# A change to a kernel

A Trainium2 kernel in raw Bass. Each change is traced through the code before it is run; then its result is given, and at the end why.

## The inputs

From the reference program:

~~~python
D_MODEL = 1024
BATCH = 1
SEQ = 256
DEPTH = 2
HEAD_DIM = 64
N_HEADS = D_MODEL // HEAD_DIM
SB_HEADS = N_HEADS // 4
DIL_HEADS = N_HEADS - SB_HEADS
DIL_PATTERNS = ((128, 1), (512, 4), (2048, 16))
DIL_GROUP_HEADS = DIL_HEADS // len(DIL_PATTERNS)
OUT_WIDTH = (SB_HEADS + DIL_GROUP_HEADS) * HEAD_DIM
BLOCK = 128
N_BUCKETS = 32
MAX_DISTANCE = 2048
D_FF = 2816
RWKV_HEAD = 64
RWKV_HEADS = D_MODEL // RWKV_HEAD
D_DECAY_LORA = 64
D_AAA_LORA = 64
D_GATE_LORA = 160
NORM_EPS = 1e-6
GN_EPS = 64e-5
NEG_INF = -1e30
N_EVEN = (DEPTH + 1) // 2
N_ODD = DEPTH // 2
GRID_W = 64
CTX_LEN = 256
Q_BLOCK = 128
ROPE_THETA = 10000.0
EPS = 1e-6
N_MOD = 6
N_BRANCH = 3
CONV_DIM = 512
CONV_WIDTH = 31
MLA_HEADS = 8
MLA_Q_RANK = 384
MLA_KV_RANK = 256
MLA_NOPE = 64
MLA_ROPE = 32
MLA_V = 64
MLA_QK = MLA_NOPE + MLA_ROPE
GQA_HEADS = 8
GQA_KV_HEADS = 2
GQA_HEAD_DIM = 64
GQA_GROUP = GQA_HEADS // GQA_KV_HEADS
FFN_CONV_WIDTH = 3
MLA_SCALE = MLA_QK ** -0.5
def setup_inputs(seed=0):
    out = dict(first_inputs(seed))
    for name, value in second_inputs(seed + 1).items():
        if name != "x":
            out[name + "_2"] = value
    return out
def setup_inputs(seed=0):
    import zlib
    import numpy as np
    out = dict(_drawn_inputs(seed))
    spreads = {}
    factors = {'attn_q_norm': 7.578,
     'attn_k_norm': 7.41,
     'rw_w1': 8.0,
     'rw_w2': 8.0,
     'rw_a1': 3.104,
     'rw_a2': 3.08,
     'rw_kk': 5.546,
     'rw_lnx_g': 2.925,
     'rw_lnx_b': 8.0,
     'ctx_2': 4.494,
     'b_mod_2': 5.698,
     'g_norm1_2': 8.0,
     'g_norm2_2': 3.517,
     'b_gate_2': 8.0,
     'conv_dw_b_2': 8.0,
     'conv_ln_g_2': 8.0,
     'conv_ln_b_2': 8.0,
     'g_q_a_2': 8.0,
     'w_q_b_2': 3.815,
     'g_kv_a_2': 8.0,
     'g_mla_q_2': 8.0,
     'g_mla_k_2': 8.0,
     'g_gqa_q_2': 8.0,
     'g_gqa_k_2': 8.0,
     'ffn_dw_b_2': 8.0}
    for name, (base, spread) in spreads.items():
        noise = np.random.default_rng([zlib.crc32(name.encode()), seed]).standard_normal(out[name].shape)
        drawn = base * np.exp(spread * noise) if base else spread * noise
        out[name] = __import__('jax').numpy.asarray(drawn.astype(out[name].dtype))
    for name, factor in factors.items():
        out[name] = (out[name] * factor).astype(out[name].dtype)
    return out
~~~

## The kernel

This version passes the check below. Parts that the changes do not touch are left out, as marked.

~~~python
from contextlib import ExitStack
import concourse.bass as bass
import concourse.mybir as mybir
import numpy as np
F32 = mybir.dt.float32
F32R = mybir.dt.float32r
BF16 = mybir.dt.bfloat16
ALU = mybir.AluOpType
ACT = mybir.ActivationFunctionType
AX_X = mybir.AxisListType.X
P = 128
D = 1024
KT = D // P
S = 256
NT = S // P
HD = 64
FF = 2816
FPAIRS = FF // 256
# ... lines 19 to 27 left out
MH, NOPE, ROPE, QK = 8, 64, 32, 96
GH, GKV = 8, 2
DEPTH = 2
ROPE_COLS = 2 * P + 4 * S
FTILES = 3 * FPAIRS
MOD_GROUP = 3
MOD_GROUPS = DEPTH * 48 // MOD_GROUP
MOD_FFNS = 4
MOD_ROUNDS = MOD_GROUPS // MOD_FFNS
QUARTERS = 4
HALVES = 2
RING = 3
BLOCKS = 16
TILE = BLOCKS * P
# ... lines 42 to 47 left out
VCOL = {}
# ... lines 49 to 54 left out
CCOL = {}
# ... lines 56 to 102 left out
def rope_constants():
# ... lines 104 to 118 left out
    c[:NOPE, 2 * P:2 * P + S] = 1
    c[NOPE:QK, 2 * P:2 * P + S], c[NOPE:QK, 2 * P + S:2 * P + 2 * S] = cos, sin
    rot, cos, sin = tables(HD)
    for i in range(2):
        r = slice(i * HD, (i + 1) * HD)
# ... lines 124 to 131 stand in the diff
    def mark(self, ins):
        ins.then_inc(self.sem, 1)
# ... lines 134 to 139 left out
class Weights:
    def __init__(self, pe, ring, loaded, freed):
        self.pe, self.ring, self.loaded, self.freed, self.n = pe, ring, loaded, freed, 0
        self.pending = False
    def take(self, blocks=1):
        t, b = divmod(self.n, BLOCKS)
        if b == 0:
            self.pe.wait_ge(self.loaded[t % RING], 16 * (t // RING + 1))
            self.pending = t > 0
        self.n += blocks
        return self.ring[:, t % RING, b * P:(b + blocks) * P]
    def used(self, mm):
        if self.pending:
            mm.then_inc(self.freed, 1)
# ... lines 154 to 160 stand in the diff
        def sb(name, cols, dt=F32, parts=P):
            return ctx.enter_context(nc.sbuf_tensor(name, [parts, cols], dt))
        def sem(name):
# ... lines 164 to 170 stand in the diff
        rstd = ctx.enter_context(nc.sbuf_tensor("rstd", [P, 2, 512], F32))
        zero_row = ctx.enter_context(nc.sbuf_tensor("zero_row", [1, 512], BF16))
        arena_at = nc.sbuf_base
        arena = sb("arena", ARENA)
# ... lines 175 to 180 stand in the diff
        scratch = nc.dram_tensor("toeplitz_rows", [DIL_HEADS, 384], F32, kind="Internal")
        def V(name, i=0):
# ... lines 183 to 185 left out
        def carve(at, *shape, parts=P):
            n = int(np.prod(shape))
            v = arena[0:parts, at:at + n]
            if len(shape) == 2:
                v = v.rearrange("p (a b) -> p a b", a=shape[0])
            if len(shape) == 3:
                v = v.rearrange("p (a b c) -> p a b c", a=shape[0], b=shape[1])
            return v
# ... lines 194 to 252 left out
        cx = carve(8400, KT, S)
        mod = [vec[:, VCOL["mod"] + 96 * l:VCOL["mod"] + 96 * l + 96].rearrange("p (m c) -> p m c", c=2) for l in range(DEPTH)]
# ... lines 255 to 275 stand in the diff
        sq_g = carve(5240, 5, S)
        stds = carve(6520, 7, S)
        std_m = carve(6264, MH, S)
        prob = carve(5240, 2, 2, 512)
        pT = [carve(7288, 2 * NT, S), glu_gate]
        STREAMS = [dict(i=0, x=cx, cond=1, layer=0, slot=0, rope=False, full=True, ready="c_ready", need=0),
                   dict(i=1, x=x[:], cond=0, layer=0, slot=S, rope=True, full=True, ready="x_ready", need=6),
                   dict(i=2, x=cx, cond=1, layer=1, slot=0, rope=False, full=False, ready="c_ready", need=2),
                   dict(i=3, x=x[:], cond=0, layer=1, slot=S, rope=True, full=True, ready="x_ready", need=8)]
        NORMS = {0: 6, 1: 8, 2: 10, 3: 11}
        FULL = {0: 0, 1: 1, 3: 2}
# ... lines 287 to 293 stand in the diff
        loaded = [sem(f"tile_loaded{i}") for i in range(RING)]
        mod_in = [sem(f"mod_loaded{i}") for i in range(2)]
        NAMES = """freed const_loaded x_loaded zero_set pe_step act_step dve_step pool_step
            sq_ready ss_ready std_ready h_ready x_ready gate_ready up_ready gate_used act_ready down_done bank_done h_scaled
            mm_ready mm_evac proj_ready bias_in bias_mm bias_row bias_out bias_ready flip_ready flip_used
            v_ready v_evac qk_sq qk_ss qk_std qk_normed sb_z sb_abs sb_log sb_sp sb_cum sb_arg sb_w sb_o merged_ready
# ... lines 300 to 306 stand in the diff
        block = ctx.enter_context(nc.Block())
        @block.sync
        def _(sp):
# ... lines 310 to 312 left out
            for t in range(RING):
                sp.dma_start(ring[:, t, :], d["weights"][t]).then_inc(loaded[t], 16)
            rounds = tiles // RING
            with sp.Fori(1, rounds) as r:
                for t in range(RING):
                    sp.wait_ge(s["freed"], (r - 1) * RING + t + 1)
                    sp.dma_start(ring[:, t, :], d["weights"][bass.ds(r * RING + t, 1)].rearrange("a p n -> (a p) n"))\
                      .then_inc(loaded[t], 16)
            for t in range(rounds * RING, tiles):
                sp.wait_ge(s["freed"], t - RING + 1)
                sp.dma_start(ring[:, t % RING, :], d["weights"][t]).then_inc(loaded[t % RING], 16)
# ... lines 324 to 327 left out
        def _(pool):
            nc.gpsimd.memset(zero_row[:], 0.0).then_inc(s["zero_set"], 1)
            def ffn(n):
                t0, u0 = ffn_tiles[n], n * FTILES
                def low(t, i=0):
                    at = (t0 + t) % RING
                    pool.wait_ge(s["w_high"], 2 * (u0 + t) + 1 + 12 * i)
                    nc.gpsimd.tensor_tensor(w_parts[:, (t0 + t) % 2, 1, TILE // 2:], ring[:, at, TILE // 2:], w_parts[:, (t0 + t) % 2, 0, TILE // 2:],
                                            ALU.subtract).then_inc(s["w_low_back"], 1)
# ... lines 337 to 339 left out
                def round_of_tiles(i, last=False):
                    for half in range(2):
                        for t in range(3):
                            low(8 + 3 * half + t, i)
                        if n < MOD_FFNS and not last:
                            pool.wait_ge(s["mod_used"], n * MOD_ROUNDS + 2 * i + half + 1)
# ... lines 346 to 348 left out
                if n < MOD_FFNS:
                    if n:
                        pool.wait_ge(s["x_ready"], (0, 2, 3, 5)[n] * QUARTERS)
                    pool.dma_start(cond_rows.rearrange("p c k -> p (c k)"), d["cond"].broadcast_to((P, 2 * D))).then_inc(s["cond_in"], 16)
# ... lines 353 to 377 left out
            for c in range(NT):
                for l in range(6):
                    for b in range(NB):
# ... lines 381 to 384 left out
                        at = CCOL["levels_t"] + l * P
# ... lines 386 to 395 left out
            pool.dma_start(cx.rearrange("p k t -> p (k t)"), d["ctx"]).then_inc(s["ctx_in"], 16)
            pool.dma_start(rope, d["rope"]).then_inc(s["ctx_in"], 16)
            def gated_channels(t):
                edge = TAPS // 2
                pool.wait_ge(s["mm_evac"], t["mm"] + 11)
                link.mark(nc.gpsimd.memset(glu[:, :, 0:edge], 0.0))
# ... lines 402 to 411 stand in the diff
            mm_n = [0]
            def norm(n):
# ... lines 414 to 418 left out
            def pairs(count, kt, rhs):
                for p in range(count):
                    if mm_n[0] >= 4:
                        pe.wait_ge(s["mm_evac"], mm_n[0] - 3)
                    for m in range(2):
                        for k in range(kt):
                            mm = pe.matmul(ps[:, mm_n[0] % 4, m * S:(m + 1) * S], w.take(), rhs(k),
                                           start=(k == 0), stop=(k == kt - 1))
                            w.used(mm)
                    mm.then_inc(s["mm_ready"], 1)
                    mm_n[0] += 1
# ... lines 430 to 436 left out
            def ffn(n, h_need):
                base, t0, u0 = n * FPAIRS, ffn_tiles[n], n * FTILES
# ... lines 439 to 444 left out
                def arrived(t, i):
                    pe.wait_ge(s["w_low_front"], u0 + t + 1 + 6 * i)
                    pe.wait_ge(s["w_low_back"], u0 + t + 1 + 6 * i)
# ... lines 448 to 452 left out
                def project(t, i, bank, opening=False):
                    arrived(t, i)
                    for m in range(2):
                        for k in range(KT):
                            if t == m == 0 and k % (KT // 2) == 0:
                                pe.wait_ge(s["h_low"], HALVES * n + 2 * k // KT + 1)
# ... lines 459 to 476 left out
                project(0, 0, 0, opening=(t0 == 0)).then_inc(s["gate_ready"], 1)
                project(1, 0, 1).then_inc(s["up_ready"], 1)
                with pe.Fori(0, (FPAIRS - 1) // 2) as i:
                    for half in range(2):
                        t, j = 2 + 3 * half, 2 * i + half
                        bank = 2 * ((half + 1) % 2)
                        project(t, i, bank).then_inc(s["gate_ready"], 1)
                        project(t + 1, i, bank + 1).then_inc(s["up_ready"], 1)
# ... lines 485 to 490 left out
            def attention(h_need):
                pe.wait_ge(s["h_ready"], HALVES * h_need)
                pairs(8, KT, lambda k: h[:, k, :])
                for g in range(2):
                    for k in range(KT):
                        wv = w.take(4)
# ... lines 497 to 503 left out
                pe.wait_ge(s["mm_evac"], 8)
# ... lines 505 to 534 left out
                for i in range(SB_HEADS):
                    o = ps[(i % 2) * HD:(i % 2 + 1) * HD, 0, (i // 2) * S:(i // 2 + 1) * S]
                    pe.matmul(o, val[:, 0, i * HD:(i + 1) * HD], z_abs[:, i, 0:S], start=True, stop=False,
                              skip_group_check=True)
                    mm = pe.matmul(o[:, P:S], val[:, 1, i * HD:(i + 1) * HD], z_abs[:, i, S:SBW], start=False, stop=True,
                                   skip_group_check=True)
# ... lines 541 to 561 left out
                def weigh(j):
                    pe.wait_ge(s["dl_pt"], j + 1)
                    o = ps[(j % 2) * HD:(j % 2 + 1) * HD, 7, (j // 2) * S:(j // 2 + 1) * S]
                    for g in range(3):
                        c = S + (GROUP * g + j) * HD
                        pe.matmul(o, val[:, 0, c:c + HD], probT[:, j % 2, g, 0:S], start=(g == 0), stop=False,
                                  skip_group_check=True)
# ... lines 569 to 717 left out
            def one(widths, kt, rhs):
                pe.wait_ge(s["mm_evac"], mm_n[0] - 3)
                for m, rows in widths:
                    for k in range(kt):
                        mm = pe.matmul(ps[rows, mm_n[0] % 4, m * S:(m + 1) * S], w.take()[:, 0:rows.stop - rows.start], rhs(k),
                                       start=(k == 0), stop=(k == kt - 1))
# ... lines 724 to 754 stand in the diff
                if full:
                    for k in range(3):
                        pe.matmul(ps[:, 4, S:2 * S], C("ones"), sq[:, 2 + k, :], start=(k == 0), stop=(k == 2))
                    for b in range(2):
# ... lines 759 to 765 stand in the diff
                        one([(0, slice(0, QK)), (1, slice(0, QK))], 3, lambda k: qa[:, k, :])
                for p in range(MH // 2):
                    pe.wait_ge(s["mm_evac"], mm_n[0] - 3)
                    wk = [w.take() for _ in range(2)]
# ... lines 770 to 774 left out
                    mm.then_inc(s["mm_ready"], 1)
                    mm_n[0] += 1
                pe.wait_ge(s["mm_evac"], mm_n[0] - 2)
                for k in range(2):
                    wv = w.take(4)
                    for tt in range(NT):
                        mm = pe.matmul(ps[:, (mm_n[0] + tt) % 4, :], kva[:, k, tt * P:(tt + 1) * P], wv, start=(k == 0), stop=(k == 1))
                        w.used(mm)
# ... lines 783 to 789 stand in the diff
                    gates_at()
                    pe.wait_ge(s["mq_sq"], n + 1)
                    for b in range(4):
                        mm = pe.matmul(ps[0:QK, 4 + b, :], ones_q, flat(sq[0:QK, 2 * b:2 * b + 2, :]), start=True, stop=True)
# ... lines 794 to 804 left out
                if t["rope"]:
# ... lines 806 to 817 left out
                    gates_at()
                    pe.wait_ge(s["rot_used"], r + 2)
                    for b in range(2):
                        pe.matmul(ps[:, 4 + b, :], rot_g, flat(q_g[:, 2 * b:2 * b + 2, :]), start=True, stop=True)
# ... lines 822 to 828 stand in the diff
                base = HEADS * n
                def head(j):
                    if j < MH:
                        return q_m[0:QK, j, :], k_m[0:QK, j, 0:keys], j // 2, j % 2
# ... lines 833 to 835 left out
                def scores(j):
                    q, k, _, _ = head(j)
# ... lines 838 to 849 left out
                def weigh(j):
                    _, _, b, half = head(j)
# ... lines 852 to 867 left out
                pe.wait_ge(s["glu_in"], 4 * (n + 1))
                for k in range(4):
                    mm = pe.matmul(ps[:, 4, 0:S], C("ones"), conv[:, k, :], start=(k == 0), stop=(k == 3))
                mm.then_inc(s["glu_sum"], 1)
                pairs(4, 4, lambda k: o_m[:, k, :])
                pe.wait_ge(s["glu_sq"], n + 1)
                for k in range(4):
                    mm = pe.matmul(ps[:, 5, 0:S], C("ones"), sq[:, k, :], start=(k == 0), stop=(k == 3))
                mm.then_inc(s["glu_ss"], 1)
                pe.wait_ge(s["at_out"], 2 * n + 2)
                pairs(4, 4, lambda k: o_g[:, k, :])
                pe.wait_ge(s["glu_out"], n + 1)
# ... lines 880 to 905 left out
        def _(actv):
# ... lines 907 to 909 left out
            def norm(n, src, need):
                count = need[1]
                for p in range(QUARTERS):
                    if need[0] in (s["x_ready"], s["c_ready"]):
                        actv.wait_ge(need[0], QUARTERS * (count - 1) + p + 1)
# ... lines 915 to 919 left out
            def shift(n, l, cond, at):
                for q in range(HALVES):
                    actv.wait_ge(s["h_scaled"], HALVES * (n - 6) + q + 1)
                    for k in range(q * KT // 2, (q + 1) * KT // 2):
                        ins = a(h[:, k, :], h[:, k, :], ACT.Identity, bias=mod[l][:, at + k, cond:cond + 1])
                    ins.then_inc(s["h_ready"], 1)
            def splitter(n):
# ... lines 927 to 933 stand in the diff
                        a(w_parts[:, to, 0, cols], ring[:, at, cols], ACT.Copy).then_inc(s["w_high"], 1)
                def begin(h_need):
                    high(0)
                    for k in range(0, KT, KT // 2):
                        actv.wait_ge(s["h_ready"], HALVES * (h_need - 1) + 2 * k // KT + 1)
                        a(h_parts[:, 0, k:k + KT // 2, :], h[:, k:k + KT // 2, :], ACT.Copy).then_inc(s["h_high"], 1)
                    high(1)
                return high, begin
            def ffn(n, h_need):
                base = n * FPAIRS
                high, begin = splitter(n)
# ... lines 945 to 954 left out
                actv.wait_ge(s["cond_in"], 16 * (n + 1))
                a(cond_rows, cond_rows, ACT.Silu).then_inc(s["cond_ready"], 1)
# ... lines 957 to 961 left out
            def copy_pairs(dsts, func=ACT.Copy):
                for dst in dsts:
                    actv.wait_ge(s["mm_ready"], mm_n[0] + 1)
                    a(dst, ps[:, mm_n[0] % 4, :].rearrange("p (m t) -> p m t", m=2), func).then_inc(s["mm_evac"], 1)
                    mm_n[0] += 1
            def attention():
                copy_pairs([qk[:, 2 * p:2 * p + 2, :] for p in range(8)])
                for g in range(2):
                    actv.wait_ge(s["v_ready"], g + 1)
                    a(val[:, :, 512 * g:512 * g + 512], ps[:, 4 + 2 * g:6 + 2 * g, :], ACT.Copy).then_inc(s["v_evac"], 1)
# ... lines 972 to 981 left out
                def take_biases(banks):
                    for b in banks:
# ... lines 984 to 986 left out
                        a(bias[:, 2 * b:2 * b + 2, 0:P], rows[:, :, P:S], ACT.Copy).then_inc(s["flip_used"], 1)
# ... lines 988 to 998 left out
                for j in range(GROUP):
# ... lines 1000 to 1005 left out
                    a(probT[:, j % 2], ps[:, b:b + 3, 0:SBW], ACT.Copy).then_inc(s["dl_pt"], 1)
            def rwkv():
                mm0 = mm_n[0]
                def evac(dst, func, bias=0.0, last=True, rows=P, m=None):
                    actv.wait_ge(s["mm_ready"], mm_n[0] + 1)
# ... lines 1011 to 1013 left out
                    if last:
                        ins.then_inc(s["mm_evac"], 1)
# ... lines 1016 to 1028 left out
                for p in range(4):
                    for m in range(2):
                        actv.wait_ge(s["mm_ready"], mm_n[0] + 1)
                        ins = a(AR[:, 2 * p + m, :, 1, :], ps[:, mm_n[0] % 4, m * S:(m + 1) * S].rearrange("p (c t) -> p c t", c=NT), ACT.Copy)
                    ins.then_inc(s["mm_evac"], 1)
                    mm_n[0] += 1
                actv.wait_ge(s["mix_ready"], 6)
                for m in range(KT):
                    if m % 2 == 0:
                        actv.wait_ge(s["mm_ready"], mm_n[0] + 1)
# ... lines 1039 to 1044 left out
                    if m % 2 == 1:
                        ins.then_inc(s["mm_evac"], 1)
# ... lines 1047 to 1053 left out
                a(rw_v, ps[:, 0:4, :].rearrange("p (c b) t -> p c (b t)", c=NT), ACT.Copy).then_inc(s["rw_v_turned"], 1)
                for c in range(NT):
                    with actv.Fori(0, 6) as l:
                        for b in range(NB):
                            actv.wait_ge(s["inv_B"], 24 * c + 4 * l + b + 1)
                            a(Bs[b].rearrange("p n t -> p (n t)"), ps[:, b, :], ACT.Copy).then_inc(s["inv_Bs"], 1)
# ... lines 1060 to 1072 left out
            def conv_ffn(n):
                base, at = n * FPAIRS, (n - 4) * FPAIRS
                high, begin = splitter(n)
                def step(j, buf, i, t, tiles=3, first=False):
                    if not first:
                        actv.wait_ge(s["conv_done"], 4 * (at + j - 1))
                    for side, (need, done) in enumerate((("gate_ready", "gate_used"), ("up_ready", "up_used"))):
                        actv.wait_ge(s[need], base + j + 1)
                        a(gp[buf][:, 2 * side:2 * side + 2, 1:S + 1], ps[:, 2 * buf + side, :].rearrange("p (m t) -> p m t", m=2),
                          ACT.Copy).then_inc(s[done], 1)
                    for k in range(min(2, tiles)):
                        high(t + k, i)
                    actv.wait_ge(s["conv_done"], 4 * (at + j) + 4)
                    if not first:
                        actv.wait_ge(s["act_ready"], base + j - 1)
                    a(silu_g[:, buf, :], tc[buf][:, 0:2, :].rearrange("p m t -> p (m t)"), ACT.Silu).then_inc(s["silu_ready"], 1)
# ... lines 1089 to 1091 left out
                step(0, 0, 0, 2, first=True)
                step(1, 1, 0, 5, first=True)
                with actv.Fori(1, (FPAIRS - 1) // 2) as i:
# ... lines 1095 to 1103 stand in the diff
                        src = src.rearrange("p (m t) -> p m t", m=fold)
                    if square is not None:
                        ins = a(square, src, ACT.Square)
# ... lines 1107 to 1109 left out
                    if last:
                        ins.then_inc(s["mm_evac"], 1)
                        mm_n[0] += 1
                evac(kva, square=sq[:, 0:2, :])
# ... lines 1114 to 1119 stand in the diff
                mm_n[0] += 1
                if full:
# ... lines 1122 to 1127 stand in the diff
                mm_n[0] += 1
                if full:
                    evac(glu_gate[:, 0:2, :], ACT.Sigmoid)
                    evac(glu_gate[:, 2:4, :], ACT.Sigmoid)
                actv.wait_ge(s["in_ss"], i + 1)
# ... lines 1133 to 1137 left out
                root(stds[:, 6, :], ps[:, 7, 0:S], HD).then_inc(s["in_std"], 1)
                if full:
                    evac(glu[:, 0:2, TAPS // 2:TAPS // 2 + S])
                    evac(glu[:, 2:4, TAPS // 2:TAPS // 2 + S])
# ... lines 1142 to 1147 stand in the diff
                    evac(v_m[:, slot // P + tt, :], fold=0)
                def merge_gates(first, count):
                    for m in range(2 * first, 2 * (first + count)):
                        evac(gates[:, m, :], ACT.Sigmoid, bias=V("b_gate", 24 * l + m), cols=slice((m % 2) * S, (m % 2 + 1) * S), fold=0,
                             last=m % 2 == 1)
                std_flat, sums = std_m[0:QK].rearrange("p m t -> p (m t)"), ps[0:QK, 4:8, :].rearrange("p b t -> p (b t)")
                if full:
# ... lines 1155 to 1157 left out
                    actv.wait_ge(s["in_normed"], i + 1)
                    root(std_flat, sums, QK).then_inc(s["mq_std"], 1)
                actv.wait_ge(s["mm_evac"], mm_n[0] if not full else mm_n[0] - 2)
                a(sq[0:QK], k_m[0:QK, :, slot:slot + S], ACT.Square).then_inc(s["mk_sq"], 1)
# ... lines 1162 to 1164 left out
                else:
                    actv.wait_ge(s["in_normed"], i + 1)
                actv.wait_ge(s["mk_ss"], i + 1)
                root(std_flat, sums, QK).then_inc(s["mk_std"], 1)
                if full:
                    merge_gates(4, 8)
                    actv.wait_ge(s["glu_gated"], n + 1)
# ... lines 1172 to 1191 left out
                actv.wait_ge(s["glu_ss"], n + 1)
                root(std[:, 0, 0:S], ps[:, 5, 0:S], CONV).then_inc(s["glu_std"], 1)
                actv.wait_ge(s["glu_norm"], n + 1)
                for k in range(4):
                    ins = a(conv[:, k, :], conv[:, k, :], ACT.Silu, bias=V("conv_ln_b", 4 * l + k))
                ins.then_inc(s["glu_out"], 1)
# ... lines 1198 to 1213 left out
            ffn(3, 6)
            for t in STREAMS:
# ... lines 1216 to 1222 stand in the diff
            link = Link(dve, s["dve_step"])
            tt, ts, stt = nc.vector.tensor_tensor, nc.vector.tensor_scalar, nc.vector.scalar_tensor_tensor
            def norm(n, src, gain):
                dve.wait_ge(s["std_ready"], n + 1)
                link(nc.vector.reciprocal(rstd[:, 0, 0:S], std[:, 0, 0:S]))
                for k in range(KT):
                    ins = stt(out=h[:, k, :], in0=src[:, k, :], scalar=gain(k), in1=rstd[:, 0, 0:S], op0=ALU.mult, op1=ALU.mult)
                    if (k + 1) % (KT // 2) == 0:
                        ins.then_inc(s["h_ready"], 1)
            def splitter(n):
                t0, u0 = ffn_tiles[n], n * FTILES
                def minus(out, whole, high):
                    return stt(out=out, in0=whole, scalar=1.0, in1=high, op0=ALU.mult, op1=ALU.subtract)
                def low(t, i=0):
                    at, to = (t0 + t) % RING, (t0 + t) % 2
                    dve.wait_ge(s["w_high"], 2 * (u0 + t) + 2 + 12 * i)
                    minus(w_parts[:, to, 1, 0:TILE // 2], ring[:, at, 0:TILE // 2], w_parts[:, to, 0, 0:TILE // 2]).then_inc(s["w_low_front"], 1)
                def begin():
                    low(0)
                    for q in range(2):
                        ks = slice(q * KT // 2, (q + 1) * KT // 2)
                        dve.wait_ge(s["h_high"], 2 * n + q + 1)
                        minus(h_parts[:, 1, ks, :], h[:, ks, :], h_parts[:, 0, ks, :]).then_inc(s["h_low"], 1)
# ... lines 1246 to 1254 left out
            def ffn(n):
                base = n * FPAIRS
                low, begin, activation = splitter(n)
                def modulate_tile(i, half, q):
                    if q == 0:
                        dve.wait_ge(mod_in[half], 16 * (n * MOD_ROUNDS // 2 + i))
                    for c, into in enumerate((mod_prod[:, half, q, :], mod_w[:, half, q, :])):
                        at = MOD_GROUP * half + q
                        ins = nc.vector.tensor_tensor_reduce(into, mod_w[:, half, q, :], cond_rows[:, c, :], 1.0, 0.0, ALU.mult, ALU.add,
                                                             mod_part[:, at, c:c + 1])
                    if q == MOD_GROUP - 1:
                        ins.then_inc(s["mod_used"], 1)
# ... lines 1267 to 1280 left out
                dve.wait_ge(s["cond_ready"], n + 1)
                rounds, before = (FPAIRS - 1) // 2 - 1, link.n
                with dve.Fori(1, rounds + 1) as i:
# ... lines 1284 to 1286 left out
                    dve.wait_ge(s["mod_used"], n * MOD_ROUNDS + 2 * i)
                    at = VCOL["mod"] + 4 * MOD_GROUP * (n * MOD_ROUNDS // 2 + i - 1)
                    sums = vec[:, bass.ds(at, 4 * MOD_GROUP)]
                    tt(sums, sums, mod_part.rearrange("p m c -> p (m c)"), ALU.add).then_inc(s["mod_done"], 1)
                    dve.wait_ge(s["mod_done"], n * MOD_ROUNDS // 2 + i)
# ... lines 1292 to 1294 left out
                for b in range(4):
# ... lines 1296 to 1300 left out
                    stt(out=xb, in0=ps[:, 4 + b, :], scalar=0.5, in1=xb, op0=ALU.mult, op1=ALU.add).then_inc(s["x_ready"], 1)
# ... lines 1302 to 1310 left out
            def attention(mm0):
# ... lines 1312 to 1314 left out
                def square(p):
                    dve.wait_ge(s["mm_evac"], mm0 + 3 + p)
# ... lines 1317 to 1491 left out
            def conv_ffn(n, t):
                base, at, l = n * FPAIRS, (n - 4) * FPAIRS, t["layer"]
# ... lines 1494 to 1497 left out
                low, begin, activation = splitter(n)
# ... lines 1499 to 1544 left out
            def stream(t, mm):
                i, full, slot, l = t["i"], t["full"], t["slot"], t["layer"]
# ... lines 1547 to 1590 left out
                if t["rope"]:
# ... lines 1592 to 1594 left out
                    tt(sq[0:QK], fold(ps[0:QK, 4:8, :]), over(sin_m, QK, MH), ALU.mult).then_inc(s["rot_used"], 1)
# ... lines 1596 to 1600 left out
                    tt(sq[0:QK], fold(ps[0:QK, 4:8, :]), over(sin_m, QK, MH), ALU.mult).then_inc(s["rot_used"], 1)
# ... lines 1602 to 1616 left out
                def row_max(j):
# ... lines 1618 to 1621 left out
                    ts(nmax[:, j % 2, :], nmax[:, j % 2, :], -(QK ** -0.5 if j < MH else HD ** -0.5), None, ALU.mult).then_inc(s["at_max"], 1)
                row_max(0)
                for j in range(HEADS):
# ... lines 1625 to 1631 left out
                    if j in (MH, HEADS - 1):
                        dve.wait_ge(s["at_o"], base + (MH if j == MH else HEADS))
                        nc.vector.tensor_copy(flat(o_m if j == MH else o_g), ps[:, 6:8, :].rearrange("p b t -> p (b t)")).then_inc(s["at_out"], 1)
                dve.wait_ge(s["glu_sum"], n + 1)
# ... lines 1636 to 1638 left out
                tt(flat(sq[:, 0:4, :]), flat(conv), flat(conv), ALU.mult).then_inc(s["glu_sq"], 1)
                for at_b, b in enumerate((1, 2, 0)):
                    for p in range(4):
                        at = mm + 33 + 4 * at_b + p
                        dve.wait_ge(s["mm_ready"], at + 1)
                        g, o = flat(gates[:, 8 * b + 2 * p:8 * b + 2 * p + 2, :]), flat(branches[:, 2 * p:2 * p + 2, :])
                        if at_b == 0:
                            tt(o, ps[:, at % 4, :], g, ALU.mult).then_inc(s["mm_evac"], 1)
                            continue
                        tt(g, ps[:, at % 4, :], g, ALU.mult).then_inc(s["mm_evac"], 1)
                        dve.wait_ge(s["mm_evac"], at + 1)
# ... lines 1650 to 1652 left out
                    if at_b == 0:
                        dve.wait_ge(s["glu_std"], n + 1)
# ... lines 1655 to 1657 left out
                        ins.then_inc(s["glu_norm"], 1)
# ... lines 1659 to 1680 left out
            norm(5, x, lambda k: V("ffn_norm", 3 * KT + k))
            ffn(3)
# ... lines 1683 to 1688 stand in the diff
    kp, mp = -(-k // P) * P, -(-n // P) * P
    if (kp, mp) != (k, n):
        m = np.pad(m, ((0, kp - k), (0, mp - n)))
    b = m.reshape(kp // P, P, mp // P, P)
# ... lines 1693 to 1701 left out
def stream_blocks(a, l, full):
    cuts, at = {}, 0
    for name, width in (("value", CONV), ("gate", CONV), ("qa", QR), ("kva", KVR), ("kr", ROPE), ("gq", GH * HD), ("gk", GKV * HD),
                        ("gv", GKV * HD), ("merge", 3 * D)):
        cuts[name] = a["w_in_2"][l][:, at:at + width]
# ... lines 1707 to 1712 stand in the diff
    if not full:
        out = [blocks_of(cuts[n]) for n in ("kva", "kr", "gk", "gv")] + keys
        return out + [padding(out)]
    out = [blocks_of(cuts["kva"]), blocks_of(cuts["qa"]), blocks_of(cuts["kr"]), blocks_of(gq), blocks_of(cuts["gk"]), blocks_of(cuts["gv"]),
           blocks_of(cuts["gate"]), blocks_of(cuts["value"])]
    out += [blocks_of(q_b[:, j]) for j in range(MH)] + keys
    out += [blocks_of(m) for m in (cuts["merge"], a["w_mla_o_2"][l], go, a["w_conv_out_2"][l], a["w_out_2"][l])]
    return out + [padding(out)]
# ... lines 1721 to 1727 stand in the diff
        at_ffn()
        return ffn_blocks(a["ffn_w_gate"][l, i], a["ffn_w_up"][l, i], a["ffn_w_down"][l, i])
    out += ffn(0, 0)
    wi = a["attn_w_in"][0]
    sbq, dl = wi[:, :3 * SB_HEADS * HD], wi[:, 3 * SB_HEADS * HD:]
    nsb, ndl = SB_HEADS * HD, DIL_HEADS * HD
    out.append(blocks_of(np.concatenate([sbq[:, :2 * nsb], dl[:, :2 * ndl]], 1)))
    v = np.concatenate([sbq[:, 2 * nsb:], dl[:, 2 * ndl:]], 1)
    out += [blocks_of(v[:, :512], "k"), blocks_of(v[:, 512:], "k")]
    out.append(blocks_of(a["attn_w_out"][0]))
    out += ffn(0, 1)
    out += ffn(1, 0)
# ... lines 1740 to 1745 stand in the diff
            up = a["w_up_2"][l]
            out += ffn_blocks(up[:, FF:], up[:, :FF], a["w_down_2"][l])
# ... lines 1748 to 1754 stand in the diff
def pack_vectors(a):
    rows = {n: a[m] for n, m in (("ffn_norm", "ffn_norm"), ("mix_norm", "mix_norm"), ("rw_mix", "rw_mix"), ("w0", "rw_w0"),
# ... lines 1757 to 1767 left out
def feature_major(t):
    n, f = t.shape
    return np.ascontiguousarray(t.T.reshape(f // P, P, n).transpose(1, 0, 2).reshape(P, -1))
def kernel(**inputs):
    import concourse.bacc as bacc
    from concourse.bass_utils import run_bass_kernel_spmd
# ... lines 1774 to 1780 stand in the diff
              "ctx": feature_major(a["ctx_2"][0]), "rope": rope_constants()}
    nc = bacc.Bacc("TRN2", target_bir_lowering=False, num_devices=1)
# ... lines 1783 to 1788 stand in the diff
~~~

## The check

Each version is built for the chip and then run in the instruction-level simulator with its race detector on. The run must end, and the outputs must be finite and agree with the reference within bounds. A version can fail by a data race, a semaphore race, a deadlock, NaN or inf, wrong values, a read of memory that it has not written, or a refusal by the build. The simulator fills memory that was never written with NaN and refuses most reads of bytes that still belong to an earlier tile.

## Change 1, to the kernel above

~~~diff
--- before.py
+++ after.py
@@ -124,8 +124,10 @@
         c[r, P + i * HD:P + (i + 1) * HD] = rot
         c[r, 2 * P + 2 * S:2 * P + 3 * S], c[r, 2 * P + 3 * S:] = cos, sin
     return c
-SPLIT_AT = 19040
-ARENA = SPLIT_AT + 6 * TILE
+SPLIT_AT = 18920
+STREAM_H_AT = 29416
+ARENA = STREAM_H_AT + KT * S
+HALF = TILE // 2
 class Link:
     def __init__(self, eng, sem):
         self.eng, self.sem, self.n, self.loop = eng, sem, 0, 0
@@ -154,7 +156,7 @@
             self.pending = False
     def skip(self):
         self.n += -self.n % BLOCKS
-def build(nc, d, out, ffn_tiles):
+def build(nc, d, out, ffn_tiles, stream_tiles):
     tiles = d["weights"].shape[0]
     ctx = ExitStack()
     with ctx:
@@ -164,7 +166,9 @@
             return ctx.enter_context(nc.semaphore(name))
         ring = ctx.enter_context(nc.sbuf_tensor("ring", [P, RING, TILE], F32))
         x = ctx.enter_context(nc.sbuf_tensor("x", [P, KT, S], F32))
+        h_at = nc.sbuf_base
         h = ctx.enter_context(nc.sbuf_tensor("h", [P, KT, S], F32))
+        half_parts = ctx.enter_context(nc.sbuf_tensor("half_parts", [P, 3, 2, HALF], F32R))
         vec = sb("vec", NV)
         const = sb("const", NC)
         std = ctx.enter_context(nc.sbuf_tensor("std", [P, 2, 512], F32))
@@ -175,6 +179,8 @@
         def parts(name, at, *shape):
             return nc.alloc_sbuf_tensor_at(name, [P, *shape], F32R, offset=arena_at + 4 * at)
         act_parts = parts("act_parts", 0, 2, 2, 2 * S)
+        stream_high = parts("stream_high", STREAM_H_AT, KT, S)
+        stream_low = nc.alloc_sbuf_tensor_at("stream_low", [P, KT, S], F32R, offset=h_at)
         w_parts = parts("w_parts", SPLIT_AT, 2, 2, TILE)
         h_parts = parts("h_parts", SPLIT_AT + 4 * TILE, 2, KT, S)
         ps = ctx.enter_context(nc.psum_tensor("ps", [P, 8, 512], F32))
@@ -255,21 +261,21 @@
         gain_mod = carve(10448, KT)
         nmax = carve(10464, 2, 2)
         rden = carve(10468, 2, 2)
-        rope = carve(10592, ROPE_COLS)
+        rope = carve(10472, ROPE_COLS)
         rot_m, rot_g = rope[0:QK, 0:QK], rope[:, P:2 * P]
         cos_m, sin_m, cos_g, sin_g = [rope[:, 2 * P + S * i:2 * P + S * (i + 1)] for i in range(4)]
-        k_m = carve(11872, MH, 2 * S)
-        k_g = carve(15968, 2 * S)
-        v_m = carve(16480, 2 * NT, MH * HD)
-        v_g = carve(18528, 2 * NT, P)
-        gates = carve(19040, 24, S)
-        q_m = carve(25184, MH, S)
-        q_g = carve(27232, 4, S)
-        qa = carve(28256, 3, S)
-        kva = carve(29024, 2, S)
-        o_m = carve(29536, 4, S)
-        o_g = carve(28256, 4, S)
-        branches = carve(25184, KT, S)
+        k_m = carve(11752, MH, 2 * S)
+        k_g = carve(15848, 2 * S)
+        v_m = carve(16360, 2 * NT, MH * HD)
+        v_g = carve(18408, 2 * NT, P)
+        gates = carve(18920, 24, S)
+        q_m = carve(25064, MH, S)
+        q_g = carve(27112, 4, S)
+        qa = carve(28136, 3, S)
+        kva = carve(28904, 2, S)
+        o_m = carve(29416, 4, S)
+        o_g = carve(28136, 4, S)
+        branches = carve(25064, KT, S)
         glu = carve(2048, 4, S + TAPS - 1)
         glu_gate = carve(3192, 4, S)
         conv = carve(4216, 4, S)
@@ -287,7 +293,14 @@
         HEADS = MH + GH
         MM_STREAM, MM_KEYS = 45, 10
         mm_first = 8 + 27
+        halves_first = 0
         for t in STREAMS:
+            t["halves"] = [*range(20), *range(25, 49)] if t["full"] else [*range(5)]
+            t["half"] = halves_first
+            halves_first += len(t["halves"])
+            t["ends"] = dict(enumerate((2, 4, 6, 8, 10, 11, 12, 14, 16, 18, 20) if t["full"] else (2, 3, 4, 5)))
+            if t["full"]:
+                t["ends"].update({21 + p: 22 + 2 * p for p in range(12)})
             t["mm"] = mm_first
             mm_first += MM_STREAM if t["full"] else MM_KEYS
         NORM_OF_FFN = {4: 8, 5: 10, 6: 13}
@@ -300,7 +313,7 @@
             dl_s dl_max dl_e dl_p dl_t dl_pt dl_o out_done
             mix_ready rw_pow rw_decay rw_sq rw_ss rw_sqrt rw_rk rw_bs rw_scaled rw_turn rw_turned rwA rwA_evac am_ready inv_B inv_Bs inv_C inv_T
             rw_kr_scaled rw_v_turned gn_mean gn_normed gn_affine y_ready rw_x rw_xs rw_u rw_us rw_y rw_s rw_ys rw_s0 gn_sum gn_sq gn_ss gn_std
-            ctx_in c_ready cond_in cond_ready mod_used mod_done w_high w_low_front w_low_back h_high h_low up_used conv_done silu_ready in_sq in_ss in_std in_normed glu_gated glu_in glu_sum glu_sq glu_ss glu_std glu_norm glu_out
+            ctx_in c_ready cond_in cond_ready mod_used mod_done w_high w_low_front w_low_back h_high h_low half_high half_low half_used stream_h_high stream_h_low up_used conv_done silu_ready in_sq in_ss in_std in_normed glu_gated glu_in glu_sum glu_sq glu_ss glu_std glu_norm glu_out
             mq_sq mq_ss mq_std mq_normed mk_sq mk_ss mk_std mk_normed rot_m_done rot_used roped at_s at_max at_e at_p at_t at_pt at_o at_out""".split()
         sems = {n: sem(n) for n in NAMES}
         s = sems
@@ -402,10 +415,21 @@
                 link.mark(nc.gpsimd.memset(glu[:, :, edge + S:S + 2 * edge], 0.0))
                 link.wait()
                 nc.gpsimd.tensor_tensor(glu[:, :, edge:edge + S], glu[:, :, edge:edge + S], glu_gate, ALU.mult).then_inc(s["glu_gated"], 1)
+            def low_halves(t, which):
+                for v in which:
+                    tile, half = divmod(t["halves"][v], 2)
+                    u = t["half"] + v
+                    pool.wait_ge(s["half_high"], u + 1)
+                    nc.gpsimd.tensor_tensor(half_parts[:, u % 3, 1, :], ring[:, (stream_tiles[t["i"]] + tile) % RING, half * HALF:(half + 1) * HALF],
+                                            half_parts[:, u % 3, 0, :], ALU.subtract).then_inc(s["half_low"], 1)
             for t in STREAMS:
                 if t["full"]:
+                    low_halves(t, range(20))
                     gated_channels(t)
+                    low_halves(t, range(20, 44))
                     ffn(4 + FULL[t["i"]])
+                else:
+                    low_halves(t, range(5))
         @block.tensor
         def _(pe):
             w = Weights(pe, ring, loaded, s["freed"])
@@ -724,31 +748,59 @@
                         w.used(mm)
                 mm.then_inc(s["mm_ready"], 1)
                 mm_n[0] += 1
+            halves = [0]
+            def split_block():
+                opens = w.n % (BLOCKS // 2) == 0
+                if opens:
+                    pe.wait_ge(s["half_low"], halves[0] + 1)
+                    w.pending = w.pending or w.n % BLOCKS == 0
+                    halves[0] += 1
+                b = w.n % (BLOCKS // 2) * P
+                w.n += 1
+                high, low = [half_parts[:, (halves[0] - 1) % 3, part, b:b + P] for part in range(2)]
+                return high, low, opens
+            def three(into, pairs_of_parts, opens, start, stop):
+                for n, (stationary, moving) in enumerate(pairs_of_parts):
+                    mm = pe.matmul(into, stationary, moving, start=start and n == 0, stop=stop and n == 2, skip_group_check=True)
+                    if n == 0:
+                        w.used(mm)
+                    if n == 1 and opens:
+                        mm.then_inc(s["half_used"], 1)
+                return mm
+            def split_one(blocks):
+                pe.wait_ge(s["mm_evac"], mm_n[0] - 3)
+                for m in blocks:
+                    for k in range(KT):
+                        high, low, opens = split_block()
+                        xh, xl = stream_high[:, k, :], stream_low[:, k, :]
+                        mm = three(ps[:, mm_n[0] % 4, m * S:(m + 1) * S], ((high, xh), (high, xl), (low, xh)), opens, k == 0, k == KT - 1)
+                mm.then_inc(s["mm_ready"], 1)
+                mm_n[0] += 1
+            def split_pairs(count):
+                for _ in range(count):
+                    split_one((0, 1))
             def stream(t):
                 i, full, slot = t["i"], t["full"], t["slot"]
-                hk = lambda k: h[:, k, :]
-                allp, kr = slice(0, P), slice(NOPE, QK)
                 flat = lambda v: v.rearrange("p a b -> p (a b)")
-                pe.wait_ge(s["h_ready"], HALVES * (NORMS[i] + 1))
-                one([(0, allp), (1, allp)], KT, hk)
+                pe.wait_ge(s["stream_h_low"], HALVES * (i + 1))
+                split_one((0, 1))
                 if full:
-                    one([(0, allp), (1, allp)], KT, hk)
-                    one([(0, allp), (1, kr)], KT, hk)
-                    pairs(2, KT, hk)
+                    split_one((0, 1))
+                    split_one((0, 1))
+                    split_pairs(2)
                 else:
-                    one([(1, kr)], KT, hk)
-                one([(0, allp)], KT, hk)
+                    split_one((1,))
+                split_one((0,))
                 pe.wait_ge(s["mm_evac"], mm_n[0] - 3)
-                wv = [w.take() for _ in range(KT)]
+                wv = [split_block() for _ in range(KT)]
                 for tt in range(NT):
-                    for k in range(KT):
-                        mm = pe.matmul(ps[:, mm_n[0] % 4, tt * S:tt * S + P], h[:, k, tt * P:(tt + 1) * P], wv[k],
-                                       start=(k == 0), stop=(k == KT - 1))
-                        w.used(mm)
+                    for k, (high, low, opens) in enumerate(wv):
+                        xh, xl = [v[:, k, tt * P:(tt + 1) * P] for v in (stream_high, stream_low)]
+                        mm = three(ps[:, mm_n[0] % 4, tt * S:tt * S + P], ((xh, high), (xl, high), (xh, low)), opens and tt == 0, k == 0, k == KT - 1)
                 mm.then_inc(s["mm_ready"], 1)
                 mm_n[0] += 1
                 if full:
-                    pairs(2, KT, hk)
+                    split_pairs(2)
                 pe.wait_ge(s["in_sq"], i + 1)
                 for k in range(2):
                     mm = pe.matmul(ps[:, 4, 0:S], C("ones"), sq[:, k, :], start=(k == 0), stop=(k == 1))
@@ -759,7 +811,7 @@
                         pe.matmul(ps[:, 5 + b, :], C("head_ones"), flat(sq_g[:, 2 * b:2 * b + 2, :]), start=True, stop=True)
                 pe.matmul(ps[:, 7, 0:S], C("head_ones"), sq_g[:, 4, :], start=True, stop=True).then_inc(s["in_ss"], 1)
                 if full:
-                    pairs(2, KT, hk)
+                    split_pairs(2)
                 pe.wait_ge(s["in_normed"], i + 1)
                 if full:
                     for p in range(MH // 2):
@@ -783,7 +835,7 @@
                         if k == 1:
                             mm.then_inc(s["mm_ready"], 1)
                 mm_n[0] += 2
-                gates_at = lambda: pairs(2, KT, hk) if full else None
+                gates_at = lambda: split_pairs(2)
                 ones_q = C("ones")[0:QK, 0:QK]
                 if full:
                     n = FULL[i]
@@ -822,7 +874,7 @@
                     pe.matmul(ps[:, 6, 0:S], rot_g, k_g[:, slot:slot + S], start=True, stop=True).then_inc(s["rot_m_done"], 1)
                     gates_at()
                 else:
-                    pairs(6, KT, hk)
+                    split_pairs(6)
                 pe.wait_ge(s["roped"], n + 1)
                 pe.wait_ge(s["mm_evac"], mm_n[0])
                 keys = slot + S
@@ -927,7 +979,7 @@
                 t0 = ffn_tiles[n]
                 def high(t, i=0):
                     at, to = (t0 + t) % RING, (t0 + t) % 2
-                    actv.wait_ge(loaded[at], 16 * ((t0 + t) // RING + 1) + 32 * i)
+                    actv.wait_ge(loaded[at], 16 * ((t0 + t) // RING + 1) + 16 * (6 // RING) * i)
                     if t >= 2:
                         actv.wait_ge(s["freed"], t0 + t - 1 + 6 * i)
                     for cols in (slice(TILE // 2, TILE), slice(0, TILE // 2)):
@@ -1095,9 +1147,25 @@
                     for half in range(2):
                         step(2 * i + half, half, i, 2 + 3 * half)
                 step(FPAIRS - 1, 0, 0, FTILES - 1, tiles=1)
+            halves = [0]
+            def high_halves(t, upto):
+                while halves[0] < t["half"] + upto:
+                    u = halves[0]
+                    tile, half = divmod(t["halves"][u - t["half"]], 2)
+                    tile += stream_tiles[t["i"]]
+                    actv.wait_ge(loaded[tile % RING], 16 * (tile // RING + 1))
+                    if u >= 3:
+                        actv.wait_ge(s["half_used"], u - 1)
+                    a(half_parts[:, u % 3, 0, :], ring[:, tile % RING, half * HALF:(half + 1) * HALF], ACT.Copy).then_inc(s["half_high"], 1)
+                    halves[0] += 1
+            def ahead(t):
+                bank = mm_n[0] - t["mm"]
+                if bank in t["ends"]:
+                    high_halves(t, min(t["ends"][bank] + 2, 20 if bank <= 10 and t["full"] else len(t["halves"])))
             def stream(t):
                 i, full, slot, l = t["i"], t["full"], t["slot"], t["layer"]
                 def evac(dst, func=ACT.Copy, bias=0.0, last=True, rows=slice(0, P), cols=slice(0, 512), fold=2, square=None, squared=None):
+                    ahead(t)
                     actv.wait_ge(s["mm_ready"], mm_n[0] + 1)
                     src = ps[rows, mm_n[0] % 4, cols]
                     if fold:
@@ -1114,6 +1182,7 @@
                 if full:
                     evac(qa[:, 0:2, :], square=sq[:, 2:4, :])
                     evac(qa[:, 2, :], cols=slice(0, S), fold=0, last=False, square=sq[:, 4, :])
+                ahead(t)
                 actv.wait_ge(s["mm_ready"], mm_n[0] + 1)
                 a(k_m[NOPE:QK, :, slot:slot + S], ps[NOPE:QK, mm_n[0] % 4, S:2 * S].unsqueeze(1).broadcast_to((ROPE, MH, S)), ACT.Copy)\
                     .then_inc(s["mm_evac"], 1)
@@ -1122,6 +1191,7 @@
                     evac(q_g[:, 0:2, :], square=sq_g[:, 0:2, :])
                     evac(q_g[:, 2:4, :], square=sq_g[:, 2:4, :])
                 evac(k_g[:, slot:slot + S], cols=slice(0, S), fold=0, square=sq_g[:, 4, :], squared="in_sq")
+                ahead(t)
                 actv.wait_ge(s["mm_ready"], mm_n[0] + 1)
                 a(v_g[:, slot // P:slot // P + NT, :], ps[:, mm_n[0] % 4, :].rearrange("p (m t) -> p m t", m=2)[:, :, 0:P], ACT.Copy)\
                     .then_inc(s["mm_evac"], 1)
@@ -1142,6 +1212,8 @@
                     for p in range(MH // 2):
                         evac(q_m[0:QK, 2 * p:2 * p + 2, :], rows=slice(0, QK), square=sq[0:QK, 2 * p:2 * p + 2, :],
                              squared="mq_sq" if p == MH // 2 - 1 else None)
+                if full:
+                    high_halves(t, 22)
                 for p in range(MH // 2):
                     evac(k_m[0:NOPE, 2 * p:2 * p + 2, slot:slot + S], rows=slice(0, NOPE))
                 for tt in range(NT):
@@ -1216,7 +1288,12 @@
                 if t["i"] in (0, 1, 2):
                     actv.wait_ge(*((s["x_ready"], 6 * QUARTERS), (s["c_ready"], 2 * QUARTERS), (s["x_ready"], 8 * QUARTERS))[t["i"]])
                 norm(NORMS[t["i"]], t["x"], (s[t["ready"]], t["need"]) if t["need"] else (s["ctx_in"], 32))
+                high_halves(t, 2)
                 shift(NORMS[t["i"]], t["layer"], t["cond"], 0)
+                for q in range(HALVES):
+                    ks = slice(q * KT // 2, (q + 1) * KT // 2)
+                    actv.wait_ge(s["h_ready"], HALVES * NORMS[t["i"]] + q + 1)
+                    a(stream_high[:, ks, :], h[:, ks, :], ACT.Copy).then_inc(s["stream_h_high"], 1)
                 stream(t)
         @block.vector
         def _(dve):
@@ -1683,6 +1760,11 @@
             dve.wait_ge(s["ctx_in"], 32)
             for t in STREAMS:
                 mod_norm(NORMS[t["i"]], t["x"], "g_norm1", t["layer"], t["cond"], 0)
+                for q in range(HALVES):
+                    ks = slice(q * KT // 2, (q + 1) * KT // 2)
+                    dve.wait_ge(s["stream_h_high"], HALVES * t["i"] + q + 1)
+                    stt(out=stream_low[:, ks, :], in0=h[:, ks, :], scalar=1.0, in1=stream_high[:, ks, :], op0=ALU.mult, op1=ALU.subtract)\
+                        .then_inc(s["stream_h_low"], 1)
                 stream(t, t["mm"])
 def blocks_of(m, by="m"):
     k, n = m.shape
@@ -1707,6 +1789,7 @@
         at += width
     gq = cuts["gq"].reshape(D, GKV, 4, HD).transpose(0, 2, 1, 3).reshape(D, GH * HD)
     go = a["w_gqa_o_2"][l].reshape(GKV, 4, HD, D).transpose(1, 0, 2, 3).reshape(GH * HD, D)
+    cuts["kr"] = np.pad(cuts["kr"], ((0, 0), (NOPE, P - QK)))
     q_b = a["w_q_b_2"][l].reshape(QR, MH, QK)
     kv_b = a["w_kv_b_2"][l].reshape(KVR, MH, NOPE + HD)
     keys = [blocks_of(kv_b[:, :, :NOPE].reshape(KVR, -1)), blocks_of(kv_b[:, :, NOPE:].reshape(KVR, -1), "k")]
@@ -1721,7 +1804,7 @@
 def padding(blocks):
     return np.zeros((-sum(len(b) for b in blocks) % BLOCKS, P, P), np.float32)
 def pack_weights(a):
-    out, ffn_tiles = [], []
+    out, ffn_tiles, stream_tiles = [], [], []
     def at_ffn():
         ffn_tiles.append(sum(len(b) for b in out) // BLOCKS)
     def ffn(l, i):
@@ -1740,6 +1823,7 @@
     out += [blocks_of(a[n][0]) for n in ("rw_w1", "rw_a1", "rw_g1", "rw_w2", "rw_a2", "rw_g2", "rw_wr", "rw_wk", "rw_wv", "rw_wo")]
     out += ffn(1, 1)
     for l, full in ((0, True), (0, True), (1, False), (1, True)):
+        stream_tiles.append(sum(len(b) for b in out) // BLOCKS)
         out += stream_blocks(a, l, full)
         if full:
             at_ffn()
@@ -1748,7 +1832,7 @@
     b = np.concatenate(out)
     n = -(-len(b) // BLOCKS)
     b = np.concatenate([b, np.zeros((n * BLOCKS - len(b), P, P), np.float32)])
-    return np.ascontiguousarray(b.reshape(n, BLOCKS, P, P).transpose(0, 2, 1, 3).reshape(n, P, TILE)), ffn_tiles
+    return np.ascontiguousarray(b.reshape(n, BLOCKS, P, P).transpose(0, 2, 1, 3).reshape(n, P, TILE)), ffn_tiles, stream_tiles
 def pack_modulation(a):
     t = a["w_mod_2"].transpose(0, 2, 1).reshape(MOD_GROUPS, MOD_GROUP, P, D).transpose(0, 2, 1, 3)
     return np.ascontiguousarray(t).reshape(MOD_GROUPS, P, MOD_GROUP * D)
@@ -1774,7 +1858,7 @@
     a = {k: np.asarray(v) for k, v in inputs.items()}
     const, sbc, one_hot, dmask = constants()
     order = [GROUP * g + j for j in range(GROUP) for g in range(3)]
-    weights, ffn_tiles = pack_weights(a)
+    weights, ffn_tiles, stream_tiles = pack_weights(a)
     arrays = {"x": feature_major(a["x"][0]), "weights": weights, "vec": pack_vectors(a), "const": const,
               "rel_bias": np.ascontiguousarray(a["rel_bias"][:, order]), "one_hot": one_hot, "dmask": dmask, "sbc": sbc,
               "cond": np.concatenate([a["c_2"], a["c_ctx_2"][None]]).reshape(1, 2 * D), "mod_weights": pack_modulation(a),
@@ -1783,6 +1867,6 @@
     arrays = {f"in_{n}": v for n, v in arrays.items()}
     d = {n[3:]: nc.dram_tensor(n, v.shape, F32, kind="ExternalInput").ap() for n, v in arrays.items()}
     out = nc.dram_tensor("out", [P, KT * S], F32, kind="ExternalOutput").ap()
-    build(nc, d, out, ffn_tiles)
+    build(nc, d, out, ffn_tiles, stream_tiles)
     got = run_bass_kernel_spmd(nc, [arrays], core_ids=[0]).results[0]["out"]
     return np.ascontiguousarray(got.reshape(P, KT, S).transpose(2, 1, 0).reshape(1, S, D))
~~~

### Trace

1. Hunks in order.
- Constants: `SPLIT_AT` 19040 to 18920, `STREAM_H_AT` 29416, `ARENA` 31464 words, `HALF` 1024.
- `build` gains `stream_tiles`; `h_at` and `half_parts` [P,3,2,1024] F32R are added.
- Aliases: `stream_high` in the arena, `stream_low` over `h`.
- `rope` through `branches` move down by 120 words.
- `STREAMS` gain `halves`, `half`, `ends`; five semaphores are added.
- Pool: `low_halves`. PE: `split_block`, `three`, `split_one`, `split_pairs`; `gates_at` loses its `full` test.
- ACT: `high_halves`, `ahead`, `stream_high`; the factor 32 becomes `16 * (6 // RING)`.
- DVE: `stream_low`. Host: `kr` padded, `stream_tiles` returned.

2. Arena layout. `rope` is 10472..11752, `k_m` to 15848, `k_g` to 16360, `v_m` to 18408, `v_g` to 18920, `gates` to 25064, `q_m` to 27112, `q_g` to 28136, `qa` to 28904, `kva` to 29416. `rden` ends at 10472, so `rope` touches it without overlap. `h_parts` runs 27112..31208, inside 31464. Other carves in 10472..10592 or 18920..19040 would lie in left-out lines; the printed ones do not collide.

3. Does it fit? Printed bytes per partition: ring 24576, x 8192, h 8192, half_parts 24576, std 4096, rstd 4096, zero_row 1024, arena 125856; together 200608. The Trainium skill's SBUF page gives about 208 KiB usable, leaving about 12,200 for `vec` and `const`. `NV` and `NC` are left out, so the total cannot be formed. Growth is 25120 bytes, and this stays an open risk.

4. Do host blocks match the halves? Full: kva 16, qa 24, kr 8, gq 32, gk 8, gv 8, gate 32, value 32, which is 160 blocks or 20 halves. q_b 24 and keys 16 make halves 20..24. Merge has 192 blocks, halves 25..48, matching `[*range(20), *range(25, 49)]`. Not full: 16+8+8+8 = 40, five halves. The `kr` pad (64, 32) puts its columns at 64..95, where ACT reads `ps[NOPE:QK, ..., S:2 * S]`. `split_one((1,))` writes that half-bank for stream 2.

5. Is the bank table right? Full banks 0..10 end at 2,4,6,8,10,11,12,14,16,18,20; banks 11..14 are q, 15..18 keys, 19..20 values, 21..32 merge, with 22+2p. DVE's `mm + 33` agrees. Stream 2 has banks 0..3 ending at 2,3,4,5, then six, matching `MM_KEYS` 10.

6. Slot reuse in `half_parts`. ACT waits `half_used >= u - 1` for u of 3 or more. The increment sits on the second matmul of an opening half. For u=3, two halves have opened, so half 0's matmuls are complete: the TensorE page states that matmuls start and complete in program order. For u=43 the count 42 means half 41 has opened and half 40, the same slot, is finished. For the first half of stream 1, u=44 waits for 43. In the value projection, `opens and tt == 0` gives one increment, and the next half opens only after both `tt` trips.

7. Can the ring be overwritten while split? `split_block` waits `half_low >= halves[0] + 1`, and the first matmul of a tile increments `freed`. Pool's subtraction waited `half_high`, so both ring readers have finished the previous tile. `w.pending = w.pending or w.n % BLOCKS == 0` and `w.used(mm)` give one increment per tile. Mixed tile 12: half 24 comes through `take`, half 25 at w.n%16=8 adds no second increment. Tile 24: half 48 is split and block 8 onward uses `take` without a load wait, but ACT's `loaded` wait reaches PE through `half_high` and `half_low`.

8. Does `ahead` deadlock? At bank 0, upto is 4; u=3 needs two opened halves, and PE opens half 1 within bank 0. Bank 2 has upto 8; u=7 needs six opened, and half 5 is inside bank 2. Bank 10 is capped at 20. Tile loads: u=5 uses tile 2, whose load needs the first use of tile 0. `high_halves(t, 22)` takes halves 25 and 26, in tiles 12 and 13. Tile 13 needs `freed` for tile 11, first used at block 176, within q_b's 160..183, whose banks ACT has already evacuated. Its `half_used` need of 20 is met by bank 10. Bank 21 has upto 24; u=23 needs 22 opened, which is both halves of that bank. The last, bank 32, is capped at 44.

9. Pool order. `low_halves(t, range(20))` precedes `gated_channels`, whose wait `t["mm"] + 11` follows the value banks. Merge halves come after it. PE can reach bank 11 without them, so no cycle forms.

10. `stream_low` over `h`. ACT reads `h` into `stream_high` and increments `stream_h_high`; DVE waits for q+1 and subtracts at the same positions, element for element. PE waits `HALVES * (i + 1)`. Stream 3 rewrites `h` only after `std_ready`, which follows ACT's evacuations of every stream 2 bank. That orders PE's reads first.

11. `stream_high` shares 29416..30440 with `o_m` and with `h_parts`. All split matmuls precede attention on PE; `o_m` is written after `at_o`. Rewriting by stream 1 follows `c_ready` 8, by stream 2 `x_ready` 32; stream 3 follows stream 2's evacuations. Closed.

12. Operands. All three products use F32R on both sides: (high, xh), (high, xl), (low, xh). Pool touches only SBUF. Accumulation starts at n=0, k=0 and stops at n=2, k=7. A second `start` in a bank clears bits and not data, as the PSUM page says; m=0 has finished by then, so its sum stays.

13. `gates_at = lambda: split_pairs(2)` no longer skips for stream 2. The printed first call is under `if full:`. ACT's `merge_gates(4, 8)` implies two calls before the last eight banks, some in left-out lines 794 to 804. A call there reached by stream 2 would wait on `half_low` that Pool has not produced while ACT waits `mk_ss`: a hang. The deciding lines are left out; no printed call does this.

14. Weighing. The riskiest new access is ACT's rewrite of a `half_parts` slot, closed by `actv.wait_ge(s["half_used"], u - 1)`. Remaining risks are the non-full `gates_at` call, the space total, and hidden carves in the shifted words. No printed line fails, so a pass is forecast, with a hang or a space refusal as alternatives.

Verdict before the run: it passes the check (chance of passing: 64 in 100).

### Result

The version passed the check.

## Why change 1 passed

A near version deadlocked:

~~~text
DeadlockException: Deadlock detected!
simulate(): machine quiescent with 24 timeline(s) still parked — deadlock:
  core 0 I-12085: parked on SemWait { wait: SyncWait { sync_type: semaphore, id: 207, ant_name: Some("half_used"), wait_mode: sem_ge_imm, wait_value: Some(21), wait_reg: None }, receive_overhead_ns: 8 }
  core 0 I-15061: parked on SemWait { wait: SyncWait { sync_type: semaphore, id: 227, ant_name: Some("mq_std"), wait_mode: sem_ge_imm, wait_value: Some(1), wait_reg: None }, receive_overhead_ns: 11 }
[cut]
~~~

From that version to this one:

~~~diff
--- before.py
+++ after.py
@@ -1214,5 +1214,5 @@
                              squared="mq_sq" if p == MH // 2 - 1 else None)
                 if full:
-                    high_halves(t, 23)
+                    high_halves(t, 22)
                 for p in range(MH // 2):
                     evac(k_m[0:NOPE, 2 * p:2 * p + 2, slot:slot + S], rows=slice(0, NOPE))
@@ -1289,5 +1289,5 @@
                     actv.wait_ge(*((s["x_ready"], 6 * QUARTERS), (s["c_ready"], 2 * QUARTERS), (s["x_ready"], 8 * QUARTERS))[t["i"]])
                 norm(NORMS[t["i"]], t["x"], (s[t["ready"]], t["need"]) if t["need"] else (s["ctx_in"], 32))
-                high_halves(t, 3)
+                high_halves(t, 2)
                 shift(NORMS[t["i"]], t["layer"], t["cond"], 0)
                 for q in range(HALVES):
~~~

The fragile place is how far ACT splits ahead in the three `half_parts` slots. `actv.wait_ge(s["half_used"], u - 1)` frees a slot only when PE opens the half after its old occupant. After the first twenty halves of stream 0, `half_used` is 20. `high_halves(t, 22)` ends at u=21, which waits for exactly 20.

With 23, u=22 waits for 21, the parked `half_used` value in the message. PE gives that increment only in the first merge bank. Before it, PE stands at `pe.wait_ge(s["mm_evac"], mm_n[0] - 2)` ahead of the value banks, which needs the first two key banks evacuated. ACT's evacuations of those follow `high_halves`, so the two wait on each other. ACT's `mq_std` comes later still, which fits the parked wait for 1. That I-12085 is ACT's instruction is likely; the message does not name the engine.

The other changed line guards the same limit. With `high_halves(t, 3)`, stream 1 would reach u=46 and wait for 45 while 44 halves are opened. The 45th needs `stream_h_low`, which follows ACT's own `shift`. Stream 0 skips the wait at u=2, so that fault is not run. With 2, u=45 waits for 44. The rule comes from the code's counts and program order; the message confirms the first case.

On a chip. No chip run of this version is shown, and a pass in the simulator leaves that open.

The trace in hindsight. The forecast was right. Step 8 decided it: it walked the split-ahead counts and found that the need of 20 is met by bank 10. It did not count the `high_halves(t, 2)` call at a stream's start; step 6 gives only "u=44 waits for 43", where u=45 is the tight one, waiting for 44.

Step 11 is false in "shares 29416..30440 with `o_m` and with `h_parts`": that range is right for `o_m`, but the overlap with `h_parts` runs to 31208.

Steps 2, 3 and 13 rested partly on left-out lines. The result settles that the space fits, that no hidden carve spoils the checked run, and that stream 2 meets no hanging `gates_at` call.

To carry over. When a producer splits ahead into rotating slots, compute the release count its last prefetch waits for at each explicit call, and check that the consumer can reach it without work the producer does only after that call.
